# A change to a kernel

A Trainium2 kernel in Tile. Each change is traced through the code before it is run; then its result is given, and at the end why.

## The inputs

From the reference program:

~~~python
D_MODEL = 1024
BATCH = 1
SEQ = 1024
DEPTH = 1
DEC_BATCH = 8
DEC_SEQ = 8
PAST_LEN = 8192
PAGE_SIZE = 128
N_META = 16
EPS = 1e-6
D_FF = 2816
N_BRANCH = 4
BRANCH_WIDTH = 256
DN_HEADS = 4
DN_DK = 64
DN_DV = 64
DN_QK = DN_HEADS * DN_DK
DN_VW = DN_HEADS * DN_DV
DN_CONV = 4
DN_CHUNK = 64
S5_WIDTH = 256
S5_GROUP = 16
S5_GROUPS = S5_WIDTH // S5_GROUP
S5_STATE = 64
LRU_WIDTH = 256
LRU_BLOCKS = 4
LRU_BLOCK = LRU_WIDTH // LRU_BLOCKS
LRU_CONV = 4
LRU_C = 8.0
CV_WIDTH = 256
CV_KERNEL = 31
IN_SIZES = (DN_QK, DN_QK, DN_VW, DN_VW, DN_HEADS, DN_HEADS, S5_WIDTH, LRU_WIDTH, LRU_WIDTH, CV_WIDTH, CV_WIDTH, N_BRANCH * D_MODEL)
N_IN = 2 * DN_QK + 2 * DN_VW + 2 * DN_HEADS + S5_WIDTH + 2 * LRU_WIDTH + 2 * CV_WIDTH + N_BRANCH * D_MODEL
kernel_name = 'hybrid_gated_parallel_decoder_step'
_first_inputs = setup_inputs
_narrow_inputs = setup_inputs
~~~

The reference program's inputs, by name, type and shape:

~~~text
x_prompt: float32 [1, 1024, 1024]
x_sample: float32 [8, 8, 1024]
state_delta: float32 [1, 8, 4, 64, 64]
state_delta_conv: float32 [1, 8, 3, 768]
state_s5_re: float32 [1, 8, 16, 64]
state_s5_im: float32 [1, 8, 16, 64]
state_lru: float32 [1, 8, 256]
state_lru_conv: float32 [1, 8, 3, 256]
state_conv: float32 [1, 8, 30, 256]
meta_tokens: float32 [16, 1024]
ffn1_norm: float32 [1, 1024]
ffn1_w_gu: float32 [1, 1024, 5632]
ffn1_w_down: float32 [1, 2816, 1024]
mix_norm: float32 [1, 1024]
w_in: float32 [1, 1024, 6408]
dn_conv_w: float32 [1, 4, 768]
dn_a_log: float32 [1, 4]
dn_dt_bias: float32 [1, 4]
dn_norm: float32 [1, 64]
s5_lam_re: float32 [1, 16, 64]
s5_lam_im: float32 [1, 16, 64]
s5_log_step: float32 [1, 16]
s5_b_re: float32 [1, 16, 64, 16]
s5_b_im: float32 [1, 16, 64, 16]
s5_c_re: float32 [1, 16, 16, 64]
s5_c_im: float32 [1, 16, 16, 64]
s5_d: float32 [1, 256]
s5_w_glu: float32 [1, 256, 512]
s5_b_glu: float32 [1, 512]
lru_conv_w: float32 [1, 4, 256]
lru_conv_b: float32 [1, 256]
lru_w_a: float32 [1, 4, 64, 64]
lru_b_a: float32 [1, 256]
lru_w_x: float32 [1, 4, 64, 64]
lru_b_x: float32 [1, 256]
lru_lam: float32 [1, 256]
cv_conv_w: float32 [1, 31, 256]
cv_conv_b: float32 [1, 256]
cv_ln_g: float32 [1, 256]
cv_ln_b: float32 [1, 256]
w_branch: float32 [1, 4, 256, 1024]
w_out: float32 [1, 1024, 1024]
ffn2_norm: float32 [1, 1024]
ffn2_w_gu: float32 [1, 1024, 5632]
ffn2_w_down: float32 [1, 2816, 1024]
final_norm: float32 [1024]
~~~

## The kernel

This version passes the check below. Parts that the changes do not touch are left out, as marked.

~~~python
import math
from contextlib import ExitStack, contextmanager
import concourse.bass as bass
import concourse.tile as tile
from concourse import mybir
F32 = mybir.dt.float32
F32R = mybir.dt.float32r
AF = mybir.ActivationFunctionType
ALU = mybir.AluOpType
MULT, ADD, SUB, MAX, MIN = ALU.mult, ALU.add, ALU.subtract, ALU.max, ALU.min
D = 1024
DFF = 2816
# ... lines 13 to 15 left out
T = TP + TS
NB = 368
# ... lines 18 to 20 left out
Q = 8
NBLK = T // Q
PBLK = TP // Q
NS = 276
NF = DFF // 128
class Rows:
    def __init__(self, slots):
        self.slots = slots
    def __getitem__(self, key):
        _, k, *sl = key
        t = self.slots[k // 2][:, k % 2]
        return t[:, sl[0]] if sl else t
class Kernel:
    def __init__(self, tc, I, O):
        self.tc, self.nc, self.I, self.O = tc, tc.nc, I, O
# ... lines 36 to 38 left out
    def pool(self, es, name, bufs=1, side="left", **kw):
        return es.enter_context(self.tc.tile_pool(name=name, bufs=bufs, side=side, **kw))
    def psum(self, shape, tag="mm"):
        self.seq += 1
        return self.ps.tile(shape, F32, tag=tag, name=f"ps_{tag}", bufs=self.PSB[tag])
    def mm(self, out, lhsT, rhs, start=True, stop=True, **kw):
# ... lines 45 to 51 left out
    def raw(self, shape, pool=None):
        return (pool or self.wp).tile(shape, F32, tag="raw", name="raw", bufs=2)
    def slot(self, pool, name, dt=F32R, shape=(2, T)):
        return pool.tile([128, *shape], dt, tag="slot", name=name)
    def load_w(self, raw, src):
        if self.after_x is not None:
            with self.tc.issue_after(self.after_x):
                self.last_w = self.nc.sync.dma_start(out=raw, in_=src).ins
            self.after_x = None
        else:
            self.last_w = self.nc.sync.dma_start(out=raw, in_=src).ins
    def weights(self, src, k, n, perm=False):
        with self.tc.high_priority():
            raw = self.raw([128, k, n])
            hi, lo = (self.wp.tile([128, k, n], F32R, tag=t, name=t, bufs=3) for t in ("whi", "wlo"))
            self.load_w(raw, src)
            h, l = hi, lo
            if perm:
                raw = raw.rearrange("p k (a g c) -> p (k a) c g", g=4, c=16)
                h, l = (t.rearrange("p k (a c g) -> p (k a) c g", g=4, c=16) for t in (hi, lo))
            self.split(h, l, raw)
# ... lines 73 to 89 left out
    def norms(self, key, after=None, tbs=range(3)):
        nc, x = self.nc, self.x
        pool, goff = self.tp, self.po[key]
        self.us = [self.slot(self.up, "u") for _ in range(8)]
        for tb in tbs:
            sl = slice(tb * NB, (tb + 1) * NB)
            with self.tc.high_priority():
                acc = [pool.tile([128, NB], F32, tag="f_s", name="n_acc") for _ in range(2)]
# ... lines 98 to 128 left out
        nc, I = self.nc, self.I
# ... lines 130 to 166 left out
    def rows_in(self, pool, cst, name, parts):
        n = sum(r for _, _, r in parts)
        t = pool.tile([128, 128], F32, tag="prow", name="prow") if pool else self.raw([128, 128])
# ... lines 170 to 185 left out
        I = self.I
# ... lines 187 to 232 left out
        I = self.I
        blocks = [(I["meta_tokens"], NMETA, 0)]
        for i in range(8):
            blocks.append((I["x_prompt"][0, 128 * i:128 * i + 128], 128, NMETA + 128 * i))
        return blocks + [(I["x_sample"].rearrange("b t d -> (b t) d"), TS, TP)]
    def load_x(self, tiles, pools):
        ts = []
        for i, n in enumerate(tiles):
            src, r, c0 = self.tokens()[n]
            if i % 2 == 0:
                xin = self.slot(pools[i // 2], "xin", F32, (2, D))
            self.nc.sync.dma_start(out=xin[:r, i % 2], in_=src)
            ts.append((xin[:, i % 2], r, c0))
        return ts
    def turn_x(self, ts, xs, pools, tags, eng):
        nc = self.nc
        for t, r, c0 in ts:
            for h in range(2):
                ps = self.psum([128, 4, 128], tags[h])
                for j in range(4):
                    k = 4 * h + j
                    self.transpose(ps[:, j, :r], t[:r, k * 128:k * 128 + 128], r)
                for b in range(c0 // NS, (c0 + r - 1) // NS + 1):
                    if b not in xs:
                        xs[b] = self.slot(pools[b], "xs", F32, (8, NS))
                    lo, hi = max(c0, NS * b), min(c0 + r, NS * (b + 1))
                    dst, src = xs[b][:, 4 * h:4 * h + 4, lo - NS * b:hi - NS * b], ps[:, :, lo - c0:hi - c0]
                    if h and eng:
                        nc.vector.tensor_copy(out=dst, in_=src)
                    else:
                        nc.scalar.copy(out=dst, in_=src)
    def stats_x(self, ts, pool, tag, dve=True):
        nc = self.nc
        st = self.tp.tile([128, 3, 4], F32, tag="f_s", name="x_s")
        m, y, tmp = (st[:, i] for i in range(3))
        nc.gpsimd.memset(m, 0.0)
        for i, (t, r, c0) in enumerate(ts):
            if pool and i % 2 == 0:
                junk = self.slot(pool, "junk", F32, (2, D))
            sq = junk[:r, i % 2] if pool else t[:r]
            if i == 1 and dve:
                nc.vector.scalar_tensor_tensor(out=sq, in0=t[:r], scalar=1.0, in1=t[:r], op0=MULT, op1=MULT,
                                               accum_out=m[:r, i:i + 1])
            else:
                nc.scalar.activation(out=sq, in_=t[:r], func=AF.Square, accum_out=m[:r, i:i + 1])
        nc.vector.tensor_scalar(out=m, in0=m, scalar1=1.0 / D, scalar2=None, op0=MULT)
        self.rsqrt_rows(m, y, tmp)
        n = 0
        ps = self.psum([128, 512], tag)
        for i, (t, r, c0) in enumerate(ts):
            self.mm(ps[:, n:n + r], y[:r, i:i + 1].to_broadcast([r, 128]), self.ident[:r, :r])
            n += r
        self.last_rs = nc.scalar.copy(out=self.rs[:, ts[0][2]:ts[0][2] + n], in_=ps[:, :n]).ins
    def squares(self, m, sl):
        nc = self.nc
        if m == 0:
            nc.scalar.activation(out=self.rs[:, sl], in_=self.x[:, m, sl], func=AF.Square)
            return
        t = self.tp.tile([128, sl.stop - sl.start], F32, tag="f_s", name="o_sq")
        nc.scalar.activation(out=t, in_=self.x[:, m, sl], func=AF.Square)
        (nc.gpsimd if m < 5 else nc.vector).tensor_tensor(out=self.rs[:, sl], in0=self.rs[:, sl], in1=t, op=ADD)
    def rms_rows(self, sl):
        with self.tc.high_priority():
            ps = self.psum([128, sl.stop - sl.start], "P")
            self.mm(ps, self.onesD, self.rs[:, sl])
            self.rsqrt_rows(ps, self.rs[:, sl], self.tp.tile([128, sl.stop - sl.start], F32, tag="f_h", name="o_t"))
    def scale(self, dst, src, b, ks=range(8)):
        for k in ks:
            g = self.po[self.gkey] + k
            self.last_dve = self.nc.vector.scalar_tensor_tensor(
                out=dst(k), in0=src(k), in1=self.rs[:, NS * b:NS * (b + 1)], op0=MULT, scalar=self.prm[:, g:g + 1], op1=MULT).ins
    def factor(self, p, i, pool, x, eng=None):
        t = self.slot(pool, f"b{p}{i}", F32R, (2, 4, NS))
        self.split(t[:, 0], t[:, 1], x, eng)
        self.B[p][i] = t[:, 0], t[:, 1]
    def b_first(self, p, u1, u2, u22, tmp, homes, skip=()):
        for i, x in ((0, u1[:, 0:4]), (1, u1[:, 4:8])):
            if i not in skip:
                self.factor(p, i, homes[i], x)
        self.nc.vector.tensor_tensor(out=tmp[:, 0:4], in0=u2[:, 0:4], in1=u1[:, 0:4], op=SUB)
        self.factor(p, 3, homes[3], tmp[:, 0:4])
        if p == 0:
            self.factor(p, 6, homes[6], u22)
# ... lines 316 to 328 stand in the diff
    def a_load(self, w, f):
        pool = (self.wp, self.gw)[f % 2]
        rs = [self.raw([128, 8, 128], pool) for _ in range(2)]
        for i, r in enumerate(rs):
            self.load_w(r, w[:, :, i * DFF + f * 128:i * DFF + (f + 1) * 128])
        return rs
    def a_parts(self, f, rs, behind=((), ())):
        pool, out = (self.wp, self.gw)[f % 2], []
        for r, b in zip(rs, behind):
            h, l = (pool.tile([128, 8, 128], F32R, tag=x, name=x, bufs=3 if pool is self.wp else None) for x in ("whi", "wlo"))
            with self.after(*b):
                self.split(h, l, r)
            out.append([(h[:, k], l[:, k]) for k in (slice(0, 4), slice(4, 8))])
        return out
    def a_prep(self, w, f):
        nc = self.nc
        with self.tc.high_priority():
            r1, r2, s23 = (self.raw([128, 8, 128], pool) for pool in (None, self.gw, self.gw))
            self.load_w(r1, w[:, :, f * 128:(f + 1) * 128])
            self.load_w(r2, w[:, :, DFF + f * 128:DFF + (f + 1) * 128])
            k1, k2 = slice(0, 4), slice(4, 8)
            def parts(t, pool, n=8):
                h, l = (pool.tile([128, n, 128], F32R, tag=x if n == 8 else f"{x}4", name=x,
                                  bufs=3 if pool is self.wp else None) for x in ("whi", "wlo"))
                self.split(h, l, t)
                return [(h[:, k], l[:, k]) for k in ((k1, k2) if n == 8 else (k1,))]
            homes = [(self.wp, self.wp, self.gw), (self.wp, self.gw, self.gw)][f % 2]
            nc.gpsimd.tensor_tensor(out=s23[:, k2], in0=r1[:, k1], in1=r2[:, k1], op=SUB)
            nc.vector.tensor_tensor(out=r2[:, k1], in0=r2[:, k1], in1=r2[:, k2], op=ADD)
            nc.vector.tensor_tensor(out=s23[:, k1], in0=r2[:, k1], in1=r1[:, k1], op=SUB)
            a11, a12 = parts(r1, homes[0])
            nc.gpsimd.tensor_tensor(out=r1[:, k2], in0=r1[:, k2], in1=s23[:, k1], op=SUB)
            s1, a22 = parts(r2, homes[1])
            s2, s3 = parts(s23, homes[2])
            s4, = parts(r1[:, k2], self.gw, 4)
        return [a11, a12, s2, s1, s3, a22, s4]
    def gate_up(self, w_in, parts):
        nc = self.nc
        w = w_in[0].rearrange("(k p) f -> p k f", p=128)
        def product(ps, a, b, first):
            n = 0
            for h, r in ((0, 0), (1, 0), (0, 1)):
                for k in range(4):
                    self.mm(ps, a[h][:, k], b[r][:, k], first and n == 0, n == 11, skip_group_check=True)
                    n += 1
        def steps(f, A, p, q):
            B, add = self.B[p], nc.vector.tensor_tensor
            e = {c: pool.tile([128, NS], F32, tag=tag, name=f"e_{c}", bufs=n)
                 for c, pool, tag, n in (("a", self.ev, "e_a", 4), ("b", self.ev, "e_a", 4), ("c", self.tp, "f_s", 2),
                                         ("u", self.tp, "f_h", 2))}
            g = self.ev.tile([128, 2, NS], F32, tag="e_g", name="e_g")
            beta = self.psum([128, NS])
            product(beta, A[0], B[0], True)
            with self.tc.high_priority():
                nc.scalar.copy(out=e["a"], in_=beta)
            yield
            gam = self.psum([128, NS], "pre")
            product(gam, A[1], B[1], True)
            with self.tc.high_priority():
                add(out=g[:, 0], in0=gam, in1=e["a"], op=ADD)
                nc.scalar.activation(out=g[:, 0], in_=g[:, 0], func=AF.Silu)
            yield
            product(beta, A[2], B[2], False)
            with self.tc.high_priority():
                nc.scalar.copy(out=e["b"], in_=beta)
            yield
            dl = self.psum([128, NS], ("vn", "o")[q])
            product(dl, A[3], B[3], True)
            yield
            product(beta, A[4], B[4], False)
            with self.tc.high_priority():
                nc.scalar.copy(out=e["c"], in_=beta)
                add(out=e["u"], in0=dl, in1=e["c"], op=ADD)
            yield
            product(beta, A[5], B[5], False)
            with self.tc.high_priority():
                add(out=g[:, 0], in0=g[:, 0], in1=beta, op=MULT)
            yield
            product(dl, A[6], B[6], False)
            with self.tc.high_priority():
                add(out=g[:, 1], in0=dl, in1=e["b"], op=ADD)
                nc.scalar.activation(out=g[:, 1], in_=g[:, 1], func=AF.Silu)
            nc.gpsimd.tensor_tensor(out=g[:, 1], in0=g[:, 1], in1=e["u"], op=MULT)
            self.dq.dma_start(out=self.hS[f, :, 2 * NS * p:2 * NS * (p + 1)], in_=g.rearrange("p a b -> p (a b)"))
            yield
        def run(*gens):
            for _ in range(7):
                for g in gens:
                    next(g)
        def plain(f, A, t, ea):
            B = self.B[0]
            ps = [self.psum([128, NS], tag) for tag in ("mm", "pre")]
            g = self.ev.tile([128, 2, NS], F32, tag="e_g", name="e_g")
            for i in range(2):
                product(ps[i], A[i][0], B[3 if t else 0], True)
                if not t:
                    with self.tc.high_priority():
                        nc.scalar.copy(out=ea[i], in_=ps[i])
            for i in range(2):
                product(ps[i], A[i][1], B[6 if t else 1], False)
                with self.tc.high_priority():
# ... lines 430 to 450 left out
        for f0 in range(0, self.NP, 2):
# ... lines 452 to 455 left out
            ea = [[self.ev.tile([128, NS], F32, tag="e_a", name="e_a", bufs=4) for _ in range(2)] for _ in fs]
# ... lines 457 to 464 left out
        for f in range(self.NP, NF):
            a = self.a_prep(w, f)
            run(*(steps(f, a, p, p) for p in range(2)))
            if f == self.NP + 3:
# ... lines 469 to 471 left out
    NP = 4
    GROUPS = [list(range(i, j)) for i, j in ((4, 8), (8, 12), (12, 16), (16, 19), (0, 4), (19, 22))]
    def load_h(self, fs):
        hs = []
        for f in fs:
            t = self.slot(self.v if f >= NF - 2 else self.up, "h")
            raw = t[:, 1].bitcast(F32)
            self.dq.dma_start(out=raw, in_=self.hS[f])
            for tb in range(3):
                sl = slice(tb * NB, (tb + 1) * NB)
                self.split(t[:, 0, sl], t[:, 1, sl], raw[:, sl])
            hs.append((t[:, 0], t[:, 1]))
        return hs
    def down(self, wd_in, start, hook=None, after=None, ends=(NB, 2 * NB, T)):
# ... lines 486 to 488 left out
        x = self.x = Rows([self.slot(self.v, "x", F32) for _ in range(4)])
# ... lines 490 to 516 left out
    def final(self, tb):
        nc, O, x, fp = self.nc, self.O, self.x, self.fp
        ys = O["y_sample"].rearrange("b t d -> (b t) d")
# ... lines 520 to 526 left out
        for i, (c0, r) in enumerate(blocks):
            yt = self.raw([128, 2, 512]) if i < 2 else fp.tile([128, 2, 512], F32, tag="fy", name="fy", bufs=2)
# ... lines 529 to 545 left out
            if n < r:
                nc.sync.dma_start(out=ys, in_=yt[n:r])
# ... lines 548 to 571 left out
    def narrow(self, c0, n, out):
        nc = self.nc
        with self.tc.high_priority():
            raw = self.raw([128, 8, n])
            w = self.wp.tile([128, 8, 64], F32R, tag="whi", name="w8", bufs=3)
            z = self.raw([128, 8, 64])
            nc.gpsimd.memset(z, 0.0)
            nc.gpsimd.tensor_copy(out=w, in_=z)
            nc.sync.dma_start(out=raw, in_=self.zcols(c0, n))
            nc.scalar.copy(out=w[:, :, :n], in_=raw)
            nc.vector.tensor_tensor(out=w[:, :, 32:32 + n], in0=raw, in1=w[:, :, :n].bitcast(F32), op=SUB)
# ... lines 583 to 621 left out
        nc, I, O = self.nc, self.I, self.O
# ... lines 623 to 752 left out
        nc, I = self.nc, self.I
# ... lines 754 to 971 left out
        nc, I = self.nc, self.I
        pre = "q_" if smp else "p_"
# ... lines 974 to 1009 left out
        A = tl("A", [1])
        nc.scalar.activation(out=A, in_=vec[:, 1:2], func=AF.Exp)
        nc.vector.tensor_scalar(out=pk[:, 1], in0=pk[:, 1], scalar1=vec[:, 0:1], scalar2=None, op0=ADD)
        sp = self.softplus(pool, pk[:, 1], n, P, pre=pre)
        g = tl("g", [n])
        nc.vector.tensor_scalar(out=g, in0=sp, scalar1=A, scalar2=-1.0, op0=MULT, op1=MULT)
        one = tl("one", [n])
        nc.vector.memset(one, 1.0)
        gc = tl("gc", [n])
        nc.vector.tensor_tensor_scan(out=gc, data0=one, data1=g, initial=0.0, op0=MULT, op1=ADD)
        eg, kd = tl("sp_e", [n]), tl("sp_s", [n])
        gl = gc[:, n - 1:n]
        nc.scalar.activation(out=eg, in_=gc, func=AF.Exp)
        nc.scalar.activation(out=kd, in_=gc, func=AF.Exp, scale=-1.0, bias=gl)
        nc.vector.tensor_tensor(out=kd, in0=kd, in1=rk, op=MULT)
        qs, bw, rowL = tl("sp_2", [n]), tl("sp_q", [n]), tl("rl", [n])
        nc.vector.tensor_tensor(out=qs, in0=rq, in1=eg, op=MULT)
        nc.vector.tensor_tensor(out=rowL, in0=beta, in1=rk, op=MULT)
        nc.vector.scalar_tensor_tensor(out=bw, in0=rowL, scalar=-1.0, in1=eg, op0=MULT, op1=MULT)
        qsS, elS = (self.qsQ, self.elQ) if smp else (self.qsP, self.elP)
        self.dq.dma_start(out=qsS.rearrange("h (c i) -> (h c) i", i=n), in_=qs)
        self.dq.dma_start(out=elS, in_=eg[:, n - 1:n])
        self.dq.dma_start(out=self.kdQ if smp else self.kdP, in_=kd)
        yield
        def over_i(v):
            return v.unsqueeze(2).to_broadcast([P, n, n])
        def over_j(v):
            return v.unsqueeze(1).to_broadcast([P, n, n])
        Dm = tl("Dm", [n, n])
        nc.vector.tensor_tensor(out=Dm, in0=over_i(gc), in1=over_j(gc), op=SUB)
        nc.gpsimd.affine_select(out=Dm, in_=Dm, compare_op=ALU.is_ge, fill=-1e30, base=0,
                                pattern=[[1, n], [-1, n]], channel_multiplier=0)
        nc.scalar.activation(out=Dm, in_=Dm, func=AF.Exp)
        nc.vector.tensor_tensor(out=Dm, in0=Dm, in1=over_j(rk), op=MULT)
        nc.vector.tensor_tensor(out=K, in0=K, in1=Dm, op=MULT)
        nc.vector.tensor_tensor(out=K, in0=K, in1=over_i(rowL), op=MULT)
        nc.gpsimd.tensor_tensor(out=Qm, in0=Qm, in1=Dm.rearrange("p i j -> p j i"), op=MULT)
        nc.gpsimd.tensor_tensor(out=Qm, in0=Qm, in1=over_j(rq), op=MULT)
        def mats_out(m, t):
            if smp:
                self.dq.dma_start(out=self.matQ[m], in_=t.rearrange("p j i -> p (j i)"))
            else:
                for h in range(4):
                    dst = self.matS[:, :, (4 * m + h) * C0:(4 * m + h + 1) * C0]
                    self.dq.dma_start(out=dst, in_=t[h * nch:(h + 1) * nch])
        mats_out(0, Qm)
        X = tl("X", [n, n])
        nc.gpsimd.memset(X, 0.0)
        nc.gpsimd.memset(X.rearrange("p a b -> p (a b)")[:, ::n + 1], 1.0)
        tmp = tl("tmp", [((n + 1) // 2) * (n // 2 + 1)])
        for j in range(n - 1):
            a, b = n - 1 - j, j + 1
            t = tmp[:, :a * b].rearrange("p (a b) -> p a b", b=b)
            nc.vector.tensor_tensor(out=t, in0=K[:, j + 1:, j:j + 1].to_broadcast([P, a, b]),
                                    in1=X[:, j:j + 1, :b].to_broadcast([P, a, b]), op=MULT)
            nc.vector.tensor_tensor(out=X[:, j + 1:, :b], in0=X[:, j + 1:, :b], in1=t, op=SUB)
        XT = X.rearrange("p i j -> p j i")
        nc.vector.tensor_tensor(out=Dm, in0=XT, in1=over_i(beta), op=MULT)
        mats_out(1, Dm)
        nc.vector.tensor_tensor(out=K, in0=XT, in1=over_i(bw), op=MULT)
        mats_out(2, K)
    def delta_chain(self):
        nc, I, O = self.nc, self.I, self.O
        with ExitStack() as es_q:
            self.qp = self.pool(es_q, "qp", 1, side="right")
            with ExitStack() as es:
                pool = self.pool(es, "chain", 1, side="right")
                yield from self.delta_prompt(pool)
            with ExitStack() as es:
                yield from self.delta_sample(self.pool(es, "smp", 1, side="right"))
            with ExitStack() as es:
                yield from self.delta_out(self.pool(es, "aout", 1, side="right"))
    def delta_prompt(self, pool):
        nc, I, O = self.nc, self.I, self.O
        self.qe = self.qp.tile([128, 2, T], F32, name="a_qe")
        qe = self.qe
        P = 4 * NCH
        kdl = pool.tile([P, C0], F32, tag="a_kd", name="a_kdl", bufs=2)
        self.dq.dma_start(out=kdl, in_=self.kdP)
        self.dq.dma_start(out=qe, in_=self.qS)
# ... lines 1090 to 1096 stand in the diff
                                                               ap=[[n, 2], [0, 64], [1, dst.shape[1]]]))
                t = qe[:, pr, NB * tb:NB * tb + NB]
                nc.gpsimd.tensor_tensor(out=t, in0=t, in1=bc, op=MULT)
        scale_q(0)
        el = pool.tile([128, 2, NCH], F32, name="a_el")
        self.elq = elq = self.qp.tile([128, 2, 8], F32, name="a_elq")
        for h2 in range(2):
            r = slice(64 * h2, 64 * h2 + 64)
            for t, s, n in ((el, self.elP, NCH), (elq, self.elQ, 8)):
                self.dq.dma_start(out=t[r], in_=bass.AP(tensor=s.tensor, offset=s.offset + h2 * n,
                                                        ap=[[0, 64], [2 * n, 2], [1, n]]))
        S = pool.tile([128, 2, 128], F32, name="a_S")
        nc.gpsimd.memset(S, 0.0)
        loads = {}
        def load(ch):
            mt = pool.tile([C0, 3, 4, C0], F32, tag="a_mt", name="a_mt", bufs=2)
            self.dq.dma_start(out=mt.rearrange("p a b c -> p (a b c)"), in_=self.matS[ch])
            tk = pool.tile([C0, 512], F32, tag="a_tk", name="a_tk", bufs=2)
            self.dq.dma_start(out=tk, in_=self.tokS[ch])
            loads[ch] = mt, tk
        load(0)
        load(1)
        ps = self.psum([C0, P], "pre")
        self.transpose(ps, kdl, P)
        kdT = pool.tile([C0, 4, NCH], F32, name="a_kdT")
        nc.vector.tensor_copy(out=kdT.rearrange("p h c -> p (h c)"), in_=ps)
        yield
        wT = None
        for ch in range(NCH):
            cs = slice(ch * C0, (ch + 1) * C0)
            mt, tk = loads.pop(ch)
            kd = pool.tile([C0, 4, 64], F32, tag="a_kd", name="a_kd", bufs=2)
            nc.gpsimd.tensor_tensor(out=kd, in0=tk[:, :256].rearrange("p (h d) -> p h d", h=4),
                                    in1=kdT[:, :, ch:ch + 1].to_broadcast([C0, 4, 64]), op=MULT)
            pv = self.psum([C0, 256], "vn")
            for h in range(4):
                self.mm(pv[:, 64 * h:64 * h + 64], mt[:, 1, h], tk[:, 256 + 64 * h:320 + 64 * h], h == 0,
                        ch == 0 and h == 3, skip_group_check=True)
            if ch:
                for pr in range(2):
                    self.mm(pv[:, 128 * pr:128 * pr + 128], wT[:, pr], S[:, pr], False, pr == 1, skip_group_check=True)
            vn = pool.tile([C0, 256], F32, tag="a_vn", name="a_vn", bufs=2)
            with self.tc.high_priority():
                nc.scalar.copy(out=vn, in_=pv)
            po = self.psum([128, 2, C0], "o")
            if ch:
                for pr in range(2):
                    self.mm(po[:, pr], S[:, pr], qe[:, pr, cs], pr == 0, False, skip_group_check=True)
            yield
            pp = self.psum([128, 2, 64], "P")
            for h in range(4):
                self.mm(pp[64 * (h % 2):64 * (h % 2) + 64, h // 2], kd[:, h], vn[:, 64 * h:64 * h + 64])
            with self.tc.high_priority():
                for h in range(4):
                    r, pr = slice(64 * (h % 2), 64 * (h % 2) + 64), h // 2
                    s = S[r, pr, r]
                    if ch:
                        nc.vector.scalar_tensor_tensor(out=s, in0=s, scalar=el[r, pr, ch:ch + 1], in1=pp[r, pr],
                                                       op0=MULT, op1=ADD)
                    else:
                        nc.vector.tensor_copy(out=s, in_=pp[r, pr])
            for h in range(4):
                self.mm(po[64 * (h % 2):64 * (h % 2) + 64, h // 2], vn[:, 64 * h:64 * h + 64], mt[:, 0, h],
                        ch == 0, h == 3 or ch == 0, skip_group_check=True)
            with self.tc.high_priority():
                nc.scalar.copy(out=qe[:, :, cs], in_=po)
            if ch + 1 < NCH:
                mt, tk = loads[ch + 1]
                pw = self.psum([128, 2, C0], "pre")
                for h in range(4):
                    self.mm(pw[64 * (h % 2):64 * (h % 2) + 64, h // 2], tk[:, 64 * h:64 * h + 64], mt[:, 2, h])
                wT = pool.tile([128, 2, C0], F32, tag="a_wT", name="a_wT", bufs=2)
                with self.tc.high_priority():
                    nc.scalar.copy(out=wT, in_=pw)
            if ch + 2 < NCH:
                load(ch + 2)
            if ch in (6, 14):
                scale_q(1 if ch == 6 else 2)
            yield
        for h in range(4):
            r = slice(64 * (h % 2), 64 * (h % 2) + 64)
            self.dq.dma_start(out=O["p_delta"][0, 0, h], in_=S[r, h // 2, r])
    def delta_sample(self, pool):
        nc, I, O = self.nc, self.I, self.O
# ... lines 1181 to 1303 left out
    def s5_setup(self, pin, pool):
        nc, I = self.nc, self.I
# ... lines 1306 to 1382 left out
        def bc(v):
            return v.unsqueeze(2).to_broadcast([128, 8, 16])
        cmul(bb[:, 0], bb[:, 1], b_in[:, 0], b_in[:, 1], bc(cr), bc(ci), fa, fb)
# ... lines 1386 to 1425 left out
                ps = self.psum([128, 2, 16], "pre")
                for k in range(2):
                    self.mm(ps[:, k], bp[r, 0, k].rearrange("p i c -> p (i c)"), ct[r, 0, 2 * q + k], True, False)
                    self.mm(ps[:, k], bp[r, 1, k].rearrange("p i c -> p (i c)"), cn[r, k], False, True)
                nc.vector.tensor_copy(out=kt[:, 4 * q + h:4 * q + 4:2], in_=ps)
        yield
        dg = tl([16, 16], "bp")
        s = I["s5_d"]
        self.dq.dma_start(out=dg, in_=s.to_broadcast([128, 256]).rearrange("p (g c) -> p g c", c=16))
        nc.gpsimd.affine_select(out=dg, in_=dg, compare_op=ALU.is_equal, fill=0.0, base=-112,
                                pattern=[[0, 16], [-1, 16]], channel_multiplier=1)
        tt(kt, kt, dg, ADD)
        z = pin.tile([128, 128], F32, tag="prow", name="s5_z")
        nc.vector.memset(z, 0.0)
        for g in range(16):
            self.dq.dma_start(out=self.mtS[:, g], in_=z)
        for j in range(8):
            self.dq.dma_start(out=self.mtS[0:16 * (j + 1), :, 16 * j:16 * j + 16], in_=kt[16 * (7 - j):])
        a8, s8, c8 = tl([8]), tl([8]), tl([8])
        ts(a8, th, 8.0, MULT)
        sincos(a8, s8, c8)
        rho = tl([8])
        nc.scalar.activation(out=rho, in_=la, func=AF.Exp, scale=8.0)
        keep = self.cmx.tile([128, 3, 8], F32, name="s5_keep")
        nc.vector.tensor_copy(out=keep[:, 0], in_=rho)
        nc.vector.tensor_copy(out=keep[:, 1], in_=pr_[:, 8])
        nc.vector.tensor_copy(out=keep[:, 2], in_=pi_[:, 8])
        self.s5k = keep
        for q in range(4):
            ks = slice(2 * q, 2 * q + 2)
            e = tl([2, 2, PBLK], "bp")
            nc.vector.memset(e[:, 0, :, 0:1], 1.0)
            nc.vector.memset(e[:, 1, :, 0:1], 0.0)
            nc.vector.tensor_copy(out=e[:, 0, :, 1], in_=c8[:, ks])
            nc.vector.tensor_copy(out=e[:, 1, :, 1], in_=s8[:, ks])
            s = 1
            while s + 1 < PBLK:
                w = min(s, PBLK - 1 - s)
                va = ta[:, :2 * w].rearrange("p (k c) -> p k c", c=w)
                vb = tb_[:, :2 * w].rearrange("p (k c) -> p k c", c=w)
                br = e[:, 0, :, s:s + 1].to_broadcast([128, 2, w])
                bi = e[:, 1, :, s:s + 1].to_broadcast([128, 2, w])
                cmul(e[:, 0, :, s + 1:s + 1 + w], e[:, 1, :, s + 1:s + 1 + w], e[:, 0, :, 1:1 + w], e[:, 1, :, 1:1 + w],
                     br, bi, va, vb)
                s += w
            self.dq.dma_start(out=self.etS[:, q], in_=e.rearrange("p m k b -> p (m k b)"))
            yield
    def s5_in(self, pool):
        nc = self.nc
        for c in range(2):
            su = pool.tile([128, 8, NBLK], F32, tag="a_v", name="b_su")
            self.ztile(1032 + 128 * c, lambda tb, ps: self.scaled(
                su[:, :, 46 * tb:46 * tb + 46].rearrange("p i b -> p b i"), ps.rearrange("p (b i) -> p b i", i=8), tb), True)
            for h in range(2):
                self.dq.dma_start(out=self.uS[2 * c + h].rearrange("i x b -> x i b"), in_=su[64 * h:64 * h + 64])
    def s5_main(self, pool):
        nc, I, O = self.nc, self.I, self.O
        fin = pool.tile([128, 2, 9, 8], F32, name="b_fin")
        st = self.prm3.rearrange("p (m b k) -> p m b k", m=2, b=8)
        def tt(o, a, b, op):
            nc.vector.tensor_tensor(out=o, in0=a, in1=b, op=op)
        def inputs(q):
            mi = pool.tile([128, 2, 2, 128], F32, tag="b_mi", name="b_mi")
            e = pool.tile([128, 2, 2, PBLK], F32, tag="b_e", name="b_e")
            self.dq.dma_start(out=mi.rearrange("p a b c -> p (a b c)"), in_=self.miS[:, q])
            self.dq.dma_start(out=e.rearrange("p a b c -> p (a b c)"), in_=self.etS[:, q])
            return mi, e
        def more(q):
            ur = pool.tile([128, 4, NBLK], F32, tag="b_ur", name="b_ur")
            mo = pool.tile([128, 2, 2, 128], F32, tag="b_mo", name="b_mo")
            mt = pool.tile([128, 4, 128], F32, tag="b_mt", name="b_mt")
            self.dq.dma_start(out=ur.rearrange("p g b -> p (g b)"),
                              in_=self.uS[q].rearrange("i (c g) b -> (i c) (g b)", g=4))
            self.dq.dma_start(out=mo, in_=self.moS[:, q])
            self.dq.dma_start(out=mt, in_=self.mtS[:, 4 * q:4 * q + 4])
            return mo, mt, ur
        nxt = inputs(0), more(0)
        yield
        yield
        for q in range(4):
# ... lines 1506 to 1513 stand in the diff
                    self.mm(ps[:, k], mi[:, k, h], ur[:, 2 * k + h])
                for m, t in enumerate((Sr, Si)):
                    nc.scalar.copy(out=t[64 * h:64 * h + 64], in_=ps[64 * m:64 * m + 64])
            t1 = self.tp.tile([128, 2, PBLK], F32, tag="f_s", name="b_t1")
            t2 = self.tp.tile([128, 2, PBLK], F32, tag="f_h", name="b_t2")
            H = pool.tile([128, 2, 2, NBLK], F32, tag="b_H", name="b_H")
            Zr = self.tp.tile([128, 2, PBLK], F32, tag="f_s", name="b_Zr")
            Zi = self.tp.tile([128, 2, PBLK], F32, tag="f_h", name="b_Zi")
            nc.gpsimd.memset(H[:, :, :, 0:1], 0.0)
            for m in range(2):
                for h in range(2):
                    nc.gpsimd.tensor_copy(out=H[64 * m:64 * m + 64, :, h, PBLK:],
                                          in_=st[64 * h:64 * h + 64, m, :, ks].rearrange("p b k -> p k b"))
            P = slice(0, PBLK)
            er, ei = e[:, 0], e[:, 1]
            tt(t1, Sr[:, :, P], er, MULT)
            tt(t2, Si[:, :, P], ei, MULT)
            tt(Zr, t1, t2, ADD)
            tt(t1, Si[:, :, P], er, MULT)
            tt(t2, Sr[:, :, P], ei, MULT)
            tt(Zi, t1, t2, SUB)
            Gr, Gi = Sr[:, :, P], Si[:, :, P]
            for k in range(2):
                rho = self.s5k[:, 0, 2 * q + k:2 * q + k + 1].to_broadcast([128, PBLK])
                for src, dst in ((Zr, Gr), (Zi, Gi)):
                    nc.vector.tensor_tensor_scan(out=dst[:, k], data0=rho, data1=src[:, k], initial=0.0,
                                                 op0=MULT, op1=ADD)
            L = PBLK - 1
            for m, (x1, y1), (x2, y2), op in ((0, (Gr, er), (Gi, ei), SUB), (1, (Gr, ei), (Gi, er), ADD)):
                tt(t1, x1, y1, MULT)
                tt(t2, x2, y2, MULT)
                for h in range(2):
                    r = slice(64 * h, 64 * h + 64)
                    tt(H[64 * m:64 * m + 64, :, h, 1:PBLK], t1[r, :, :L], t2[r, :, :L], op)
                tt(fin[:, m, 0, ks].unsqueeze(2), t1[:, :, L:], t2[:, :, L:], op)
            lr = self.s5k[:, 1, ks].unsqueeze(2).to_broadcast([128, 2, 8])
            lm = self.s5k[:, 2, ks].unsqueeze(2).to_broadcast([128, 2, 8])
            hr, hi = (st[:, m, :, ks].rearrange("p b k -> p k b") for m in range(2))
            for m, (a, b_), op, s in ((0, (lr, lm), SUB, Sr), (1, (lm, lr), ADD, Si)):
                tt(t1[:, :, :8], hr, a, MULT)
# ... lines 1554 to 1564 stand in the diff
                    g = 2 * k + h
                    self.mm(ps[:, k], mt[:, g], ur[:, g], True, False)
                    self.mm(ps[:, k], mo[:, k, h], H[:, k, h], False, True)
                nc.scalar.copy(out=ys[:, h::2], in_=ps)
            if q < 3:
                nxt = early, more(q + 1)
            self.dq.dma_start(out=self.yS[q].rearrange("i (c g) b -> (i c) (g b)", g=4),
                              in_=ys.rearrange("p g b -> p (g b)"))
        for m, (a, b_) in enumerate((("p_s5_re", "s_s5_re"), ("p_s5_im", "s_s5_im"))):
            v = "o b (k g) p -> (o b k) (g p)"
            self.rows_out(fin[:, m].rearrange("p b k -> p (b k)"), 72, [
                (O[a].rearrange(v, g=2), 0, 8), (O[b_].rearrange(v, g=2), 8, 72)])
    def s5_glu(self, pool):
        nc, I = self.nc, self.I
        w = [pool.tile([128, 2, 512], F32R, tag=t, name=t) for t in ("whi", "wlo")]
        raw = self.raw([128, 2, 512])
        for q in range(4):
            r = slice(64 * (q % 2), 64 * (q % 2) + 64)
            nc.sync.dma_start(out=raw[r, q // 2], in_=I["s5_w_glu"][0, 64 * q:64 * q + 64].rearrange(
                "(g c) n -> c g n", c=16))
        self.split(*w, raw)
        for tb in range(3):
            yh = pool.tile([128, 2, NB], F32R, tag="b_yh", name="b_yh")
            yl = pool.tile([128, 2, NB], F32R, tag="b_yl", name="b_yl")
            y = pool.tile([128, 2, 8, 46], F32, tag="b_yt", name="b_yt")
            bs = slice(46 * tb, 46 * tb + 46)
            for q in range(4):
                self.dq.dma_start(out=y[64 * (q % 2):64 * (q % 2) + 64, q // 2],
                                  in_=self.yS[q, :, :, bs].rearrange("i x b -> x i b"))
            for c in range(2):
                ge = self.np.tile([128, NB], F32, tag="n_acc0", name="b_ge")
                nc.scalar.activation(out=ge.rearrange("p (b i) -> p b i", i=8), in_=y[:, c].rearrange("p i b -> p b i"),
                                     func=AF.Gelu_apprx_tanh)
                self.split(yh[:, c], yl[:, c], ge)
            yield
            if tb == 0:
                yield
            for c in range(2):
                pg = self.psum([128, NB], "pre")
                pb = self.psum([128, NB], "pre")
                for ps, o in ((pg, 128 * c), (pb, 256 + 128 * c)):
                    for k in range(2):
                        self.mm3(ps, (w[0][:, k, o:o + 128], w[1][:, k, o:o + 128]), (yh[:, k], yl[:, k]), k == 0, k == 1)
                sg = self.np.tile([128, NB], F32, tag="n_acc0", name="b_sg")
                nc.scalar.activation(out=sg, in_=pb, func=AF.Tanh, scale=0.5, bias=self.hb[:, c:c + 1])
                nc.gpsimd.tensor_scalar(out=sg, in0=sg, scalar1=0.5, scalar2=0.5, op0=MULT, op1=ADD)
                nc.vector.scalar_tensor_tensor(out=sg, in0=pg, scalar=self.col("s5_b_glu", c), in1=sg, op0=ADD, op1=MULT)
                sl = slice(tb * NB, (tb + 1) * NB)
                os = pool.tile([128, 2, NB], F32R, tag="b_yt", name="b_os")
                self.out_split(1, c, sl, sg, os[:, 0], os[:, 1])
    def s5(self):
        yield
        yield
        yield
        with ExitStack() as es:
            yield from self.s5_main(self.pool(es, "bpool", 1))
        with ExitStack() as es:
            yield from self.s5_glu(self.pool(es, "glu", 1))
    def merge(self, pool, n, first, merged):
        nc = self.nc
        bh, bl = ([pool.tile([128, T], F32R, tag=f"s{2 * i + k}", name=f"g_b{i}") for k in range(2)] for i in range(2))
        for k in range(2):
            self.dq.dma_start(out=bh[k].bitcast(F32), in_=self.brS[n][0, k])
            self.dq.dma_start(out=bl[k].bitcast(F32), in_=self.brS[n][1, k])
        wb = self.I["w_branch"][0, n].rearrange("(k p) d -> p k d", p=128)
        pw = None
        for m in range(8):
            w = self.weights(self.zcols(2312 + 1024 * n + 128 * m), 8, 128)
            if m % 4 == 0:
                pw = self.weights(wb[:, :, 128 * m:128 * m + 512], 2, 512)
            o = 128 * (m % 4)
            if merged is not None:
                mg = merged[:, m]
            else:
                mg = pool.tile([128, T], F32, tag=f"s{4 + m % 2}", name="g_mg")
            if not first:
                with self.tc.issue_after(self.last_w):
                    self.dq.dma_start(out=mg, in_=self.mgS[m])
            def gate(tb):
                ps = self.psum([128, NB])
# ... lines 1645 to 1673 left out
    def w_out(self, done):
        nc, I, x = self.nc, self.I, self.x
        wo = I["w_out"][0].rearrange("(k p) d -> p k d", p=128)
        self.us = [self.slot(self.up, "u") for _ in range(8)]
# ... lines 1678 to 1703 left out
    def build(self):
        nc, tc, I, O = self.nc, self.tc, self.I, self.O
        root = ExitStack()
        self.PSB = {"mm": 3, "pre": 2, "vn": 1, "P": 1, "o": 1}
        with root:
# ... lines 1709 to 1725 left out
            self.uS, self.yS = dram("uS", [4, 8, 64, NBLK]), dram("yS", [4, 8, 64, NBLK])
# ... lines 1727 to 1744 left out
            def gu_pools(es):
                self.gw, self.ev = self.pool(es, "gw", 2), self.pool(es, "ev", 2)
# ... lines 1747 to 1754 left out
            tmps, us, homes = {}, {}, ([up] * 7, [v, v, up, v, v, v, v])
            def parts(a_load):
# ... lines 1757 to 1760 left out
                def first():
# ... lines 1762 to 1780 left out
                    self.factor(0, 1, up, u[:, 4:8])
# ... lines 1782 to 1791 left out
                def second():
# ... lines 1793 to 1796 left out
                    self.b_first(0, us[0], us[1], us[1][:, 4:8], tmps[0], homes[0], (0, 1))
# ... lines 1798 to 1804 left out
                def third():
                    self.b_rest(0, us[0], us[1], us[1][:, 4:8], tmps[0], homes[0])
                def fifth():
                    u22 = self.raw([128, 4, NS], self.gw)
                    for b in (2, 3):
                        self.scale(lambda k: u22[:, k - 4] if b == 3 and k > 3 else xs[b][:, k], lambda k: xs[b][:, k], b)
                    tmp = self.slot(v, "bt", F32, (8, NS))
                    self.b_first(1, xs[2], xs[3], u22, tmp, homes[1])
                    self.b_rest(1, xs[2], xs[3], u22, tmp, homes[1])
# ... lines 1814 to 1834 left out
            es_g, es_c, es_a, es_d = (ExitStack() for _ in range(4))
# ... lines 1836 to 1847 left out
            with ExitStack() as es:
                pp = self.pool(es, "ppool", 1, side="right")
                for _ in self.delta_problem(pp, 4 * NCH, C0, False):
                    pass
            self.np = self.pool(es_v, "np", 1, side="right")
# ... lines 1853 to 1877 left out
            self.x = Rows([self.slot(v, "x", F32) for _ in range(4)])
# ... lines 1879 to 1888 left out
            def done(b):
                if b == 0:
                    ub[0] = block(v, 0, rows(0))
                    self.factor(0, 0, v, ub[0][:, 0:4])
            self.w_out(done)
            def parts(a_load):
                tmps, us = {}, {}
                homes = [None] + [up] * 6, [v, v, v, v, up, v, up]
                def first():
                    raws = {0: a_load(0), 1: a_load(1)}
                    self.factor(0, 1, up, ub[0][:, 4:8])
                    return raws
                def second():
                    us[1] = block(up, 1, rows(1))
                    tmps[0] = self.slot(up, "bt", F32, (8, NS))
                    self.b_first(0, ub[0], us[1], us[1][:, 4:8], tmps[0], homes[0], (0, 1))
                def third():
                    self.b_rest(0, ub[0], us[1], us[1][:, 4:8], tmps[0], homes[0])
                def fourth():
                    u22 = self.raw([128, 4, NS], self.gw)
                    u2, u3 = (self.slot(up, "ub", F32, (8, NS)) for _ in range(2))
                    for u, b in ((u2, 2), (u3, 3)):
                        self.scale(lambda k: u22[:, k - 4] if b == 3 and k > 3 else u[:, k], rows(b), b)
                    tmp = self.slot(v, "bt", F32, (8, NS))
                    self.b_first(1, u2, u3, u22, tmp, homes[1])
                    self.b_rest(1, u2, u3, u22, tmp, homes[1])
# ... lines 1915 to 1930 left out
def kernel(**inputs):
    import numpy as np
# ... lines 1933 to 1935 left out
    arrays, I, O = {}, {}, {}
    for name, a in inputs.items():
        a = np.ascontiguousarray(a)
# ... lines 1939 to 1941 left out
        I[name] = nc.dram_tensor(f"in_{name}", a.shape, mybir.dt.from_np(a.dtype), kind="ExternalInput").ap()
    for name, shape in _OUTS:
        O[name] = nc.dram_tensor(f"out_{name}", shape, F32, kind="ExternalOutput").ap()
# ... lines 1945 to 1947 left out
    return tuple(r.results[0][f"out_{name}"] for name, _ in _OUTS)
~~~

## The check

Each version is built for the chip and then run in the instruction-level simulator with its race detector on. The run must end, and the outputs must be finite and agree with the reference within bounds. A version can fail by a data race, a semaphore race, a deadlock, NaN or inf, wrong values, a read of memory that it has not written, or a refusal by the build. The simulator fills memory that was never written with NaN and refuses most reads of bytes that still belong to an earlier tile. Tile gives a tile its slot at its first write; tiles of one tag take their slots in the order in which the code first writes them, while other ready work may be reordered; a deadlock over slots is found when the kernel is built.

## Change 1, to the kernel above

~~~diff
--- before.py
+++ after.py
@@ -316,13 +316,14 @@
     def b_rest(self, p, u1, u2, u22, tmp, homes):
         b11, b21, b12 = u1[:, 0:4], u1[:, 4:8], u2[:, 0:4]
         (self.nc.vector if p else self.nc.gpsimd).tensor_tensor(out=b12, in0=u22, in1=b12, op=SUB)
+        if p:
+            self.factor(p, 6, homes[6], u22, self.nc.gpsimd)
         self.nc.vector.tensor_tensor(out=tmp[:, 4:8], in0=b12, in1=b11, op=ADD)
         self.factor(p, 2, homes[2], tmp[:, 4:8])
         self.nc.gpsimd.tensor_tensor(out=b21, in0=b21, in1=tmp[:, 4:8], op=SUB)
         if p:
             self.factor(p, 5, homes[5], b21)
             self.factor(p, 4, homes[4], b12)
-            self.factor(p, 6, homes[6], u22)
         else:
             self.factor(p, 4, homes[4], b12)
             self.factor(p, 5, homes[5], b21)
@@ -1090,7 +1091,7 @@
         def scale_q(tb):
             w = min(NB, TP - NB * tb)
             for pr in range(2):
-                bc = self.np.tile([128, NB], F32, tag="n_acc0", name="a_bc")
+                bc = self.np.tile([128, NB], F32, tag="a_bc", name="a_bc")
                 for s, n, o, dst in ((self.qsP, TP, NB * tb, bc[:, :w]), (self.qsQ, TS, 0, bc[:, w:])):
                     if dst.shape[1]:
                         self.dq.dma_start(out=dst, in_=bass.AP(tensor=s.tensor, offset=s.offset + 2 * pr * n + o,
@@ -1506,8 +1507,8 @@
             ks = slice(2 * q, 2 * q + 2)
             (mi, e), (mo, mt, ur) = nxt
             yield
-            yield
-            Sr, Si = (pool.tile([128, 2, NBLK], F32, tag=f"b_S{m}", name="b_S") for m in range(2))
+            S = pool.tile([128, 2, 2, NBLK], F32, tag="b_S", name="b_S")
+            Sr, Si = S[:, 0], S[:, 1]
             for h in range(2):
                 ps = self.psum([128, 2, NBLK], "pre")
                 for k in range(2):
@@ -1554,11 +1555,10 @@
                 tt(t2[:, :, :8], hi, b_, MULT)
                 tt(t1[:, :, :8], t1[:, :, :8], t2[:, :, :8], op)
                 tt(fin[:, m, 1:, ks].rearrange("p b k -> p k b"), t1[:, :, :8], s[:, :, PBLK:], ADD)
-            ys = pool.tile([128, 4, NBLK], F32, tag="b_y", name="b_y")
+            ys = pool.tile([128, 4, NBLK], F32, tag="b_S", name="b_y")
             early = inputs(q + 1) if q < 3 else None
-            yield
-            yield
-            yield
+            for _ in range(4):
+                yield
             for h in range(2):
                 ps = self.psum([128, 2, NBLK], "pre")
                 for k in range(2):
~~~

### Trace

1. Hunk by hunk.
- `b_rest`: for p = 1, `self.factor(p, 6, homes[6], u22)` moves from last place to just after the b12 subtraction and names `self.nc.gpsimd`. This touches tag "slot" of pool `homes[6]` and the order of first writes b16, b12, b15, b14.
- `scale_q`: `bc` goes from tag "n_acc0" to its own tag "a_bc" in pool np (bufs 1).
- `s5_main`, loop head: one yield fewer. Sr and Si become halves of one tile S [128, 2, 2, NBLK], tag "b_S".
- `s5_main`, loop tail: `ys` moves from tag "b_y" to "b_S", and three yields become four.

2. Data of the moved factor. `factor` does `t = self.slot(pool, ...)` then `self.split(t[:, 0], t[:, 1], x, eng)`. For p = 1, u22 is `self.raw([128, 4, NS], self.gw)`, filled by `scale` before `b_first`. Nothing between the old place and the new one writes u22, so the values are the same. The operands are SBUF tiles, which GpSimd may access. The body of `split` is left out. `self.B[p][6]` is assigned either way.

3. Size of a slot. `(2, T)` with T = 3·368 = 1104 is 2208 words. `(8, NS)` = 8·276 = 2208 and `(2, 4, NS)` = 2208. So x, u, h, ub, bt, xs and every factor share one tag per pool, and each takes one whole slot. Does the new order still have a slot for each first write?

4. Slot counts of v and up. The `bufs` of both are in left-out lines, but printed users bound them. `self.us` holds 8 tiles in up. `down` holds 4 "x" tiles in v, and `load_h` puts f = 20 and 21 in v, which is 6 together if all are live. In up, two groups of four h make 8. The printed use therefore points to v = 6 and up = 8; the allocation lines themselves are not visible.

5. Second MLP (`fourth`), old order, up = 8. `homes[0] = [None] + [up] * 6` puts b01..b06 in up, which is 6. `u2, u3` in up make 8, after us[1] and tmps[0] are gone. `homes[1] = [v, v, v, v, up, v, up]`.
- b10, b11, b13 and b12 go to v beside b00 and tmp, which is 6 in v.
- The b21 subtraction is tmp's last read, so b15 takes tmp's slot.
- b15 reads b21 = u2[:, 4:8], the last use of u2, so u2's slot in up frees and b14 takes it.
- b14 reads b12 = u3[:, 0:4], the last use of u3, so b16 takes u3's slot.
The chain closes with no slot spare in up or v, and only because b16 comes last.

6. Same place, new order. b16 is the first of tag "slot" in up to be written after u2 and u3. All 8 are held by b01..b06, u2 and u3.
- Can u2 free without b16? Its last readers are `tensor_tensor(out=tmp[:, 4:8], in0=b12, in1=b11)`, the b21 subtraction and factor 5. The b21 subtraction stands behind b16's split on GpSimd in the code, but b16 lacks a slot and other ready work may be reordered, so the subtraction can go ahead. b15 goes to v in tmp's slot, u2 frees, and b16 takes it.
- Next b14 needs a slot in up. The holders are b01..b06, b16 and u3.
- u3 frees only after its last reader, which is `self.factor(p, 4, homes[4], b12)`, the very split that writes b14.
- b14 waits for u3's slot and u3 waits for b14's split.

7. Could one of the other seven free in time? b01..b06 are read by `steps(f, a, 0, 0)` for all f from NP = 4 to 21. `run` alternates `for p in range(2)`, and p = 1 reads `B[1][4]` in its fifth step (`product(beta, A[4], B[4], False)`, after beta's earlier products). B[0] is read again for the next f, whose PSUM tiles follow p = 1's in the tags. So none of b01..b06 is released before b14 exists. b16 is itself read at every f by `product(dl, A[6], B[6], False)`. With 8 slots the cycle is closed.

8. First MLP (`fifth`). `homes[1]` is `[v, v, up, v, v, v, v]` and homes[0] is `[up] * 7`. up holds b00..b06 plus b12, which is 8. v must hold tmp, b10, b11 and b13. The pools of xs[2] and xs[3] are in left-out lines.
- If they are in v, that makes 6. In the old order b15 takes tmp's slot, b14 takes xs[2]'s and b16 takes xs[3]'s, an exact fit like step 5.
- In the new order b16 takes tmp's slot. b15 then finds tmp's slot gone, xs[2] still holding b21, which only b15's own split releases, and xs[3] holding b12 for b14, which follows b15.
That is the same cycle, met earlier in the program. The use of a separate raw tile for u22 fits this reading: it lets xs[3] be released before b16 is written.

9. `a_bc`. NB = 368 gives 1472 bytes, one slot, in pool np. Both pr trips of `scale_q` reuse it: the multiply on `t` reads bc, then the next trip's DMA write waits for that release. TP = 1040 gives w = 368, 368, 304, and at tb = 2 the remaining 64 columns come from qsQ, so all of bc is written before it is read. Space grows by 1472 bytes on the right side, while bpool on the left shrinks (step 10). No total can be formed from the printed lines.

10. `s5_main`. NBLK = 1104/8 = 138. S is 2·2·138 = 552 words and ys is 4·138 = 552, so they are equal. Tags b_S0, b_S1 and b_y came to 1104 + 1104 + 2208 = 4416 bytes and now come to 2208. With bufs 1:
- q = 0: S is written by the scalar copies and last read by `s[:, :, PBLK:]` in the m loop (s = Sr, then Si), before `ys` is first written by `nc.scalar.copy(out=ys[:, h::2], in_=ps)`. H, which the output products read, is its own tile.
- q = 1: S needs ys released by the yS DMA, whose source is only ys. The same holds for q = 3, whose ys ends in the final DMA.
No circle arises here. Both h trips write 64 partitions of `Sr`/`Si`, so S is whole before it is read.

11. Yields. The old loop had 2 + 3 per q and the new one has 1 + 4, still 5 per trip, so the interleaving with the other generators keeps its length. Code before the S tile now runs one step earlier; tile dependencies order it.

12. Weighing. The s5 and a_bc edits close, apart from an unformed space total for 1472 bytes. The moved factor breaks a slot rotation in which each of b15, b14 and b16 inherits the slot its predecessor's split releases. The residual doubt is the unseen slot counts of v and up, which printed users put at exactly 6 and 8. The forecast is a slot deadlock found at build, before any value is computed.

Verdict before the run: it deadlocks (chance of passing: 8 in 100).

### Result

The version deadlocked.

~~~text
DeadlockException: Deadlock detected!
Tile b15_919 (needed by I-920, InstTensorCopy from kernel.py::81) is waiting for a slot of tag 'slot' of pool 'v' (bufs=6); all of that tag's slots are held by b10_900, b11_903, b13_907, b16_911, xs_270, xs_566.
Tile whi_1173 (needed by I-1175, InstTensorCopy from kernel.py::81) is waiting for a slot of tag 'whi' (without tag= or offset=, a tile's tag is its name) of pool 'gw' (bufs=2); all of that tag's slots are held by whi_1169, whi_942.
Tile raw_1849 (needed by I-1852, InstDMACopy from kernel.py::62) is waiting for a slot of tag 'raw' (without tag= or offset=, a tile's tag is its name) of pool 'wp' (bufs=2); all of that tag's slots are held by raw_1387, raw_1618.
Tile raw_1389 (needed by I-1392, InstTensorTensor from kernel.py::357) is waiting for a slot of tag 'raw' (without tag= or offset=, a tile's tag is its name) of pool 'gw' (bufs=2); all of that tag's slots are held by raw_1158, raw_1388.
Tile ps_o_1288 (needed by I-1289, InstMatmult from kernel.py::45) is waiting for a slot of tag 'o' of pool 'psum' (bufs=1); all of that tag's slots are held by ps_o_1057.
Tile ps_mm_1417 (needed by I-1418, InstMatmult from kernel.py::45) is waiting for a slot of tag 'mm' of pool 'psum' (bufs=3); all of that tag's slots are held by ps_mm_1186, ps_mm_1205, ps_mm_974.
Tile e_g_1204 (needed by I-1247, InstTensorTensor from kernel.py::389) is waiting for a slot of tag 'e_g' (without tag= or offset=, a tile's tag is its name) of pool 'ev' (bufs=2); all of that tag's slots are held by e_g_1185, e_g_973.
Tile ps_pre_1465 (needed by I-1466, InstMatmult from kernel.py::45) is waiting for a slot of tag 'pre' of pool 'psum' (bufs=2); all of that tag's slots are held by ps_pre_1234, ps_pre_1450.
If the tiles on a line above must be live at the same time, raise bufs= for their tag or give some of them another tag.
  line 1945, in kernel: with tile.TileContext(nc, schedule_with_timeline_sim=True) as tc:
~~~

## Trying a fix

Step 8 found this fault: `b15_919` wants tag "slot" of v (bufs=6), held by `b10_900`, `b11_903`, `b13_907`, `b16_911`, `xs_270`, `xs_566`. The two xs tiles are likely xs[2] and xs[3]. A repair must write b16 last; its GpSimd engine may stay.

~~~diff
--- before.py
+++ after.py
@@ -317,6 +317,4 @@
         b11, b21, b12 = u1[:, 0:4], u1[:, 4:8], u2[:, 0:4]
         (self.nc.vector if p else self.nc.gpsimd).tensor_tensor(out=b12, in0=u22, in1=b12, op=SUB)
-        if p:
-            self.factor(p, 6, homes[6], u22, self.nc.gpsimd)
         self.nc.vector.tensor_tensor(out=tmp[:, 4:8], in0=b12, in1=b11, op=ADD)
         self.factor(p, 2, homes[2], tmp[:, 4:8])
@@ -325,4 +323,5 @@
             self.factor(p, 5, homes[5], b21)
             self.factor(p, 4, homes[4], b12)
+            self.factor(p, 6, homes[6], u22, self.nc.gpsimd)
         else:
             self.factor(p, 4, homes[4], b12)
~~~

The first writes run b12, b15, b14, b16 again: b15 takes tmp's slot, b14 the one that b15's split frees, b16 the one that b14's split frees, in both MLPs. Of the change, the GpSimd split, `a_bc` and the s5 edits remain. Their risk is space: np gains 1472 bytes, while `glu`, at 17024 bytes, now exceeds bpool's 15424 and takes back part of the 2208 saved. The total rests on left-out lines, so some doubt stays. Chance of passing: 87 in 100.

The patched version passed the check.

The run confirms that writing b16 last ends the deadlock and that the GpSimd split, `a_bc` and the s5 edits fit and compute correctly together; the patched version was not run on a chip, and no run tested one of those edits alone. The patch cures the fault and gives up the early place of b16's split. "must write b16 last" holds only for these homes and slot counts. One edit serves both MLPs.

## Why change 1 failed

The rule comes from the statement of Tile under "The check": a slot is given at the first write, and tiles of one tag are first written in code order. In the changed code b16 is written before b15 and takes tmp's slot in v; the next slot, that of the xs tile that holds b21, is released only after b15's own split, which cannot run without a slot. Before the change `self.factor(p, 6, homes[6], u22)` stood last, so each write of the tail found a slot already released.

On a chip. The build stops while the instructions are being ordered, so no program exists and nothing reaches a chip.

The trace in hindsight. Step 8 decided it. It offered only as a condition that the xs tiles lie in v, and step 4 inferred v = 6; the result settles both. up = 8 is not shown by any message, and the second-MLP cycle of steps 5 to 7 was never reached.

Step 11 is false: "Code before the S tile now runs one step earlier". Nothing stands between the remaining yield and S; the code from S to the tail's yields runs earlier.

Step 12 is false: b15 "inherits the slot its predecessor's split releases". By step 5 itself it takes tmp's slot, freed by the b21 subtraction.

The space doubt on `a_bc` and the s5 edits is settled: the patched version keeps them and passed.

To carry over. When a change alters the order of first writes among tiles that share one tag in a full pool, list the holders at each first write and check that some slot can be released without that tile's own write, a later write of the tag, or work that waits for either.
